# A change to a kernel

A Trainium2 kernel in Tile. Each change is traced through the code before it is run; then its result is given, and at the end why.

## The inputs

From the reference program:

~~~python
D_MODEL = 1024
BATCH = 1
SEQ = 128
DEPTH = 2
DEC_BATCH = 1
DEC_SEQ = 512
PAST_LEN = 128
GRID_W = 64
N_EVEN = (DEPTH + 1) // 2
N_ODD = DEPTH // 2
MIX_A = D_MODEL // 2
H_B = D_MODEL // 256
DH_B = 64
W_B = H_B * 2 * DH_B
H_C = D_MODEL // 128
DH_C = 64
W_C = H_C * DH_C
H_D = D_MODEL // 128
KV_D = H_D // 4
DH_D = 64
W_D = H_D * DH_D
MIX_WIDTH = MIX_A + W_B
IN_EVEN = 3 * MIX_A + 3 * W_B
IN_ODD = 3 * W_C + W_D + 2 * KV_D * DH_D
D_FF = 4 * D_MODEL
CONV_W = 3
NA_WIN_R = 8
NA_WIN_C = 16
SWA_WINDOW = 128
SWA_BLOCK = 128
Q_BLOCK = 128
DENSE_KEY_LIMIT = 2048
ROPE_BASE = 10000.0
EPS = 1e-6
NEG = -1e30
kernel_name = 'hybrid_diffusion_ctx_prefix_step'
_drawn_inputs = setup_inputs
def setup_inputs(seed: int = 0) -> dict:
    key = jax.random.key(seed)
    ks = iter(jax.random.split(key, 40))
    def nrm(shape, scale):
        return jax.random.normal(next(ks), shape, jnp.float32) * scale
    def gain(shape):
        return 1.0 + nrm(shape, 0.05)
    return {
        'x_prompt': nrm((BATCH, SEQ, D_MODEL), 1.0),
        'x_sample': nrm((DEC_BATCH, DEC_SEQ, D_MODEL), 1.0),
        'cache_diff_k': nrm((DEC_BATCH, N_EVEN, H_B, 2, PAST_LEN, DH_B), 1.0),
        'cache_diff_v': nrm((DEC_BATCH, N_EVEN, H_B, PAST_LEN, 2 * DH_B), 1.0),
        'cache_na_k': nrm((DEC_BATCH, N_ODD, H_C, PAST_LEN, DH_C), 1.0),
        'cache_na_v': nrm((DEC_BATCH, N_ODD, H_C, PAST_LEN, DH_C), 1.0),
        'cache_swa_k': nrm((DEC_BATCH, N_ODD, KV_D, PAST_LEN, DH_D), 1.0),
        'cache_swa_v': nrm((DEC_BATCH, N_ODD, KV_D, PAST_LEN, DH_D), 1.0),
        'c': nrm((DEC_BATCH, D_MODEL), 1.0),
        'c_ctx': nrm((D_MODEL,), 1.0),
        'mod_w': nrm((DEPTH, D_MODEL, 6 * D_MODEL), D_MODEL ** -0.5),
        'mod_b': nrm((DEPTH, 6 * D_MODEL), 0.02),
        'norm_mix_pre': gain((DEPTH, D_MODEL)),
        'norm_mix_post': gain((DEPTH, D_MODEL)),
        'norm_mlp_pre': gain((DEPTH, D_MODEL)),
        'norm_mlp_post': gain((DEPTH, D_MODEL)),
        'w_in_even': nrm((N_EVEN, D_MODEL, IN_EVEN), D_MODEL ** -0.5),
        'conv_w': nrm((N_EVEN, CONV_W, MIX_A), CONV_W ** -0.5),
        'lambda_q1': nrm((N_EVEN, DH_B), 0.1),
        'lambda_k1': nrm((N_EVEN, DH_B), 0.1),
        'lambda_q2': nrm((N_EVEN, DH_B), 0.1),
        'lambda_k2': nrm((N_EVEN, DH_B), 0.1),
        'subln': gain((N_EVEN, 2 * DH_B)),
        'w_in_odd': nrm((N_ODD, D_MODEL, IN_ODD), D_MODEL ** -0.5),
        'rpb': nrm((N_ODD, H_C, 2 * NA_WIN_R - 1, 2 * NA_WIN_C - 1), 0.1),
        'sink': nrm((N_ODD, H_D), 0.5),
        'w_out': nrm((DEPTH, MIX_WIDTH, D_MODEL), MIX_WIDTH ** -0.5),
        'mlp_w1': nrm((DEPTH, D_MODEL, D_FF), D_MODEL ** -0.5),
        'mlp_w2': nrm((DEPTH, D_FF, D_MODEL), D_FF ** -0.5),
    }
def setup_inputs(seed=0):
    import zlib
    import numpy as np
    out = dict(_drawn_inputs(seed))
    spreads = {}
    factors = {'lambda_q2': 8.0, 'lambda_k2': 7.97, 'subln': 18.305, 'rpb': 5.797, 'sink': 8.0}
    for name, (base, spread) in spreads.items():
        noise = np.random.default_rng([zlib.crc32(name.encode()), seed]).standard_normal(out[name].shape)
        drawn = base * np.exp(spread * noise) if base else spread * noise
        out[name] = jnp.asarray(drawn.astype(out[name].dtype))
    for name, factor in factors.items():
        out[name] = (out[name] * factor).astype(out[name].dtype)
    return out
~~~

## The kernel

This version passes the check below. Parts that the changes do not touch are left out, as marked.

~~~python
import math
from contextlib import ExitStack, contextmanager
from itertools import chain
import numpy as np
import concourse.bass as bass
import concourse.tile as tile
from concourse import mybir
from concourse.masks import make_identity
F32 = mybir.dt.float32
F32R = mybir.dt.float32r
AF = mybir.ActivationFunctionType
ALU = mybir.AluOpType
AX = mybir.AxisListType
PSUM = bass.MemoryType.PSUM
DRAM = bass.MemoryType.DRAM
P = 128
D = 1024
KC = 8
T = 640
NT = 5
NS = 4
HD = 64
EPS = 1e-6
NEG = -1e30
LAM_INIT = 0.8 - 0.6 * math.exp(-0.3 * 0)
GROUPS = ((0, 256), (256, 384))
DEEP = 3
N_PE = 2
X0 = 0
LOOK = 2
ROOT = 32.0
class Trunk:
    def __init__(self, ctx, tc, I, O):
        self.tc, self.nc, self.I, self.O = tc, tc.nc, I, O
        pool = lambda name, **k: ctx.enter_context(tc.tile_pool(name=name, **k))
        self.const = pool("const", bufs=1)
        self.rowp = pool("rowp", bufs=1)
        self.stats = pool("stats", bufs=10)
        self.small = pool("small", bufs=8)
        self.wpool = pool("w", bufs=1)
        self.s10 = pool("s10", bufs=10)
        self.shared = pool("shared", bufs=1)
        self.ps = pool("ps", bufs=1, space=PSUM)
        self.dram = pool("scratch", bufs=1, space=DRAM)
        self.n = self.turn = self.deep = 0
        self.begun = []
    def nm(self, s):
        self.n += 1
        return f"{s}_{self.n}"
    def slot(self, name, dt=F32, c=640):
        t = self.s10.tile([P, 4, c], dt, tag="s10", name=self.nm(name))
        return t
    SHARED = {"t2": (512, 4)}
    PHASES = {
        "first": ({"x0": (1024, 1), "acc1": (512, 4), "mw": (2048, 4), "ab": (8, 16)}, {"acc": (512, 2), "tp": (512, 2)}),
        "mix0": ({"ln": (1024, 3), "ck0": (512, 1), "v0": (768, 2), "e": (640, 4), "pT": (640, 3), "cb": (642, 1)}, {"big": (1024, 2)}),
        "mix1": ({"ln": (1024, 4), "cvs": (2048, 1), "e": (512, 3), "pT": (512, 2), "mask": (768, 1), "win": (384, 1), "bias": (1024, 2), "ckT": (512, 1)},
                 {"s": (512, 2), "pe": (512, 2)}),
        "wide": ({"ln": (1024, 4), "G": (1024, 2), "x": (1024, 3), "t3": (512, 6)}, {"tp": (512, 4)}),
    }
    @contextmanager
    def phase(self, name):
        sb, ps = self.PHASES[name]
        with self.tc.tile_pool(name=self.nm(name), bufs=1, reuse_waits="tile") as a, \
                self.tc.tile_pool(name=self.nm(name + "ps"), bufs=1, space=PSUM, reuse_waits="tile") as b:
            old = getattr(self, "cur", None)
            self.cur = (sb, ps, a, b)
            self.wide = name in ("first", "wide")
            yield
            self.cur = old
    def tk(self, name, w=1024, dt=F32, tag=None):
        sb, _, pool, _ = self.cur
        tag = tag or (name if name in sb else "t2" if w <= 512 else "ln")
        if tag in self.SHARED:
            sb, pool = self.SHARED, self.shared
        return pool.tile([P, w], dt, tag=tag, bufs=sb[tag][1], name=self.nm(name))
    def pp(self, tag):
        _, ps, _, pool = self.cur
        return pool.tile([P, ps[tag][0]], F32, tag=tag, bufs=ps[tag][1], name=self.nm(tag))
    def sm(self, name, w=8):
        return self.small.tile([P, w], F32, tag="sm", name=self.nm(name))
    def mm(self):
        self.turn += 1
        if self.wide:
            turn = self.turn % (3 + self.deep)
            if turn > 2:
                return self.pp("tp")
            if turn == 2:
                return self.po()
        return self.ps.tile([P, 512], F32, tag="mm", bufs=2, name=self.nm("mm"))
    def po(self):
        return self.ps.tile([P, 512], F32, tag="po", bufs=1, name=self.nm("po"))
    def pt(self):
        return self.ps.tile([P, 512], F32, tag="pt", name=self.nm("pt"))
    def constants(self):
        nc, I, c = self.nc, self.I, self.const
        self.ident = c.tile([P, P], F32, name="ident")
        make_identity(nc, self.ident)
        self.ones = c.tile([P, 1], F32, name="ones")
        nc.vector.memset(self.ones, 1.0)
        self.mhalf = c.tile([P, 8], F32, name="mhalf")
# ... lines 102 to 108 left out
        self.cols = c.tile([P, 93], F32, name="cols")
# ... lines 110 to 114 left out
        self.modb = c.tile([P, 96], F32, name="modbc")
# ... lines 116 to 120 left out
        self.silu = c.tile([P, 8, 2], F32, name="silu")
# ... lines 122 to 127 left out
        self.subl = c.tile([P, 1], F32, name="subl")
# ... lines 129 to 131 left out
        for li in range(2):
            for w in range(2):
                self.A[li, w] = c.tile([P, 2, 8], F32, name=f"A{li}{w}")
                self.B[li, w] = c.tile([P, 2, 8], F32, name=f"B{li}{w}")
        self.grow = self.dram.tile([8, 1024], F32, name="grow")
        self.xs = [self.dram.tile([T, D], F32, name=f"xs{i}") for i in range(3)]
        self.vs = self.dram.tile([512, 512], F32, name="vs")
        self.rp = self.dram.tile([8, 8, 63, 8], F32, name="rp")
        self.bw = self.dram.tile([8, 16, 8, 384], F32, name="bw")
    def late_constants(self):
        nc, I, c = self.nc, self.I, self.const
        self.cos = c.tile([P, 4, 64], F32, name="cos")
        nc.sync.dma_start(self.cos, I["cos"].rearrange("(j p) d -> p j d", p=P))
        self.sin = c.tile([P, 4, 64], F32, name="sin")
# ... lines 146 to 153 left out
        self.neglam = c.tile([P, 1], F32, name="neglam")
        nc.vector.tensor_tensor(self.neglam, d[:, 1:2], d[:, 0:1], ALU.subtract)
        nc.vector.tensor_scalar(self.neglam, self.neglam, -LAM_INIT, None, ALU.add)
        self.sinkb = c.tile([P, 8], F32, name="sinkb")
        nc.sync.dma_start(self.sinkb, I["sink"].to_broadcast([P, 8]))
        self.nsink = c.tile([P, 8], F32, name="nsink")
        nc.vector.tensor_scalar(self.nsink, self.sinkb, -1.0, None, ALU.mult)
    def raw(self):
        return self.wpool.tile([P, 2, 512], F32, tag="raw", bufs=3, name=self.nm("raw"))
    def unit(self, w, r0, cols, lo):
        nc = self.nc
        hl = self.wpool.tile([P, 2, 2, 512], F32R, tag="hl", bufs=4, name=self.nm("hl"))
        width = sum(n for _, n in cols)
        raw = self.raw()[:, :, :width]
        d = 0
        for c0, n in cols:
            nc.sync.dma_start(raw[:, :, d:d + n], w[r0:r0 + 256, c0:c0 + n].rearrange("(k p) n -> p k n", p=P))
            d += n
        hi = hl[:, 0, :, :width]
        nc.scalar.copy(hi, raw)
        eng = nc.vector if lo == "dve" else nc.gpsimd
        eng.tensor_tensor(hl[:, 1, :, :width], raw, hi.bitcast(F32), ALU.subtract)
        return hl
    def slab(self, w, r0, cols, lo="dve", nu=4):
        return [self.unit(w, r0 + u * 256, cols, lo) for u in range(nu)]
    def gemm_tok(self, units, lhi, llo, out, width=512):
        nc = self.nc
        nk = 2 * len(units)
        for kc in range(nk):
            u = units[kc // 2]
            hi, lo = u[:, 0, kc % 2, :width], u[:, 1, kc % 2, :width]
            nc.tensor.matmul(out, lhi(kc), hi, start=kc == 0, stop=False)
            nc.tensor.matmul(out, lhi(kc), lo, start=False, stop=False)
            nc.tensor.matmul(out, llo(kc), hi, start=False, stop=kc == nk - 1)
    def gemm_feat(self, units, m, rhi, rlo, out):
        nc = self.nc
        for kc in range(KC):
            u = units[kc // 2]
            hi = u[:, 0, kc % 2, m * P:(m + 1) * P]
            lo = u[:, 1, kc % 2, m * P:(m + 1) * P]
            nc.tensor.matmul(out, hi, rhi(kc), start=kc == 0, stop=False)
            nc.tensor.matmul(out, hi, rlo(kc), start=False, stop=False)
            nc.tensor.matmul(out, lo, rhi(kc), start=False, stop=kc == KC - 1)
    def background(self, jobs, n=1):
        for job in self.begun:
            job()
        self.begun = []
        for _ in range(n):
            if jobs:
                with self.tc.high_priority(-300):
                    self.begun.append(jobs.pop(0)())
    def weave(self, main, n_main, fill, n_fill):
        done = 0
        for i in range(n_main):
            while done * n_main < i * n_fill:
                next(fill)
                done += 1
            next(main)
        for _ in main:
            pass
        for _ in range(n_fill - done):
            next(fill)
    def mod_dest(self, li, vec, k0, ps, rows=None, out=None):
        nc = self.nc
        w, is_scale = vec // 3, vec % 3 == 1
        pv = ps.rearrange("p (k c) -> p c k", c=2)
        n = pv.shape[2]
        b = self.modb[:, li * 48 + vec * 8 + k0:][:, :n].unsqueeze(1).to_broadcast([P, 2, n])
        cs = slice(k0, k0 + n)
        t = self.sm("t", 2 * n).rearrange("p (c k) -> p c k", c=2)
        if vec % 3 == 2:
            nc.vector.tensor_tensor(t, pv, b, ALU.add)
            g = self.npost(li, w)[:, cs].unsqueeze(1).to_broadcast([P, 2, n])
            nc.vector.tensor_tensor(t, t, g, ALU.mult)
            nc.tensor.transpose(rows, t.rearrange("p c k -> p (c k)"), self.ident)
            row = self.rowp.tile([8, P], F32, tag="grow", name=self.nm("grow"))
# ... lines 230 to 243 left out
    def mod_acc(self, acc, w, kc, first):
        nc = self.nc
        for c in range(2):
            s = self.silu[:, kc, c:c + 1]
            if first:
                nc.vector.tensor_scalar(acc[:, c, :], w, s, None, ALU.mult)
            else:
                nc.vector.scalar_tensor_tensor(acc[:, c, :], w, s, acc[:, c, :], ALU.mult, ALU.add)
    def mod_load(self, k):
        nc = self.nc
        w = self.tk("mw", 2048).rearrange("p (k v n) -> p k v n", v=2, n=P)
        for v in (1, 0):
            c0 = v * 1024 + k * P
            nc.sync.dma_start(w[:, :, v, :], self.I["mod_w"][0][:, c0:c0 + P].rearrange("(k p) n -> p k n", p=P))
        return w.rearrange("p k v n -> p k (v n)")
    def mod_chunk(self, k, w):
        nc = self.nc
        p = self.pt() if k % 3 == 2 else self.pp("tp")
        acc = self.tk("acc1", 512).rearrange("p (c n) -> p c n", c=2)
        for kc in range(N_PE, KC):
            self.mod_acc(acc, w[:, kc, :], kc, kc == N_PE)
        out = []
        for v in (1, 0):
# ... lines 267 to 269 left out
            for c in range(2):
                nc.tensor.matmul(p[:, 2 * v + c:2 * v + c + 1], acc[:, c, v * P:(v + 1) * P], self.ones,
                                 start=N_PE == 0, stop=N_PE == 0 or c == 1)
            out.append(self.tk("ab", 2))
            self.mod_dest(0, v, k, p[:, 2 * v:2 * v + 2], out=out[-1].unsqueeze(2))
        return out
    def mod_slab(self, li, vec, half):
        nc = self.nc
        mw = self.I["mod_w"][li]
        c0 = vec * 1024 + half * 512
        acc = self.tk("acc").rearrange("p (c n) -> p c n", c=2)
        for u in range(4):
            r = self.tk("mraw").rearrange("p (k n) -> p k n", k=2)
            nc.sync.dma_start(r, mw[u * 256:(u + 1) * 256, c0:c0 + 512].rearrange("(k p) n -> p k n", p=P))
            for j in range(2):
                self.mod_acc(acc, r[:, j, :], 2 * u + j, u + j == 0)
        return lambda: self.mod_sum(li, vec, half, acc)
    def mod_sum(self, li, vec, half, acc):
        nc = self.nc
        p = self.mm()
        for k in range(4):
            for c in range(2):
                nc.tensor.matmul(p[:, 2 * k + c:2 * k + c + 1], acc[:, c, k * P:(k + 1) * P], self.ones,
                                 start=True, stop=True)
        self.mod_dest(li, vec, half * 4, p[:, 0:8], p[:8, P:2 * P])
    def rstd(self, ss):
        nc = self.nc
        nc.gpsimd.tensor_scalar(ss[:, 0:1], ss[:, 0:1], ss[:, 1:2], D * EPS, ALU.add, ALU.add)
        nc.gpsimd.tensor_tensor(ss[:, 0:1], ss[:, 0:1], self.mhalf[:, :1], ALU.pow)
        return ss[:, 0:1]
    def new_h(self, name="h"):
        return [[self.slot(name + "hi", F32R) for _ in range(2)], [self.slot(name + "lo", F32R) for _ in range(2)]]
    def square_sum(self, x, ss, junk):
        self.nc.scalar.activation(junk, x, AF.Square, accum_out=ss)
    def normed_T(self, x, junk):
# ... lines 305 to 309 left out
        nc.vector.tensor_scalar(x, x, self.rstd(ss), None, ALU.mult)
        out = []
        for n in range(2):
            p = self.pp("tp")
            for k in range(4):
                nc.tensor.transpose(p[:, k * P:(k + 1) * P], x[:, n * 512 + k * P:n * 512 + (k + 1) * P], self.ident)
            out.append(p.rearrange("p (k n) -> p k n", n=P))
        return out
    def split(self, hi, lo, v, eng=None):
        self.nc.scalar.copy(hi, v)
        (eng or self.nc.vector).tensor_tensor(lo, v, hi.bitcast(F32), ALU.subtract)
    def pre_norm(self, x, t, li, w, H):
        nc = self.nc
        cond = 0 if t < NS else 1
        A, B = self.A[li, w][:, cond, :], self.B[li, w][:, cond, :]
        cs = slice(t * P, (t + 1) * P)
        vs = [self.tk("v", 512, tag="t3") for _ in range(2)]
        for g, p in enumerate(self.normed_T(x, vs)):
            v = vs[g].rearrange("p (k n) -> p k n", n=P)
            for j in range(4):
                k = 4 * g + j
                if g:
                    nc.scalar.activation(v[:, j], p[:, j], AF.Identity, bias=B[:, k:k + 1], scale=A[:, k:k + 1])
                else:
                    nc.vector.tensor_scalar(v[:, j], p[:, j], A[:, k:k + 1], B[:, k:k + 1], ALU.mult, ALU.add)
            self.split(H[0][g][:, :, cs], H[1][g][:, :, cs], v)
    def load_gates(self, gi):
        G = []
        for c in range(2):
            g = self.tk("G")
            self.nc.sync.dma_start(g, self.grow[gi * 2 + c:gi * 2 + c + 1, :].to_broadcast([P, D]))
            G.append(g)
        return G
    def x_in(self, stage, t):
        if stage < 0:
            return self.I["x_sample"][t * P:(t + 1) * P, :] if t < NS else self.I["x_prompt"]
        return self.xs[stage][t * P:(t + 1) * P, :]
    def gate_first(self, Y0, t, G):
        ss = self.stats.tile([P, 2], F32, tag="yss", name=self.nm("yss"))
        self.square_sum(Y0[:, t, :], ss[:, 0:1], self.tk("junk", 512, tag="t3"))
        self.nc.gpsimd.tensor_tensor(Y0[:, t, :], Y0[:, t, :], G[0 if t < NS else 1][:, 0:512], ALU.mult)
        return ss
    def post_norm(self, y0, y1, ss, t, stage, G):
        nc = self.nc
        x = self.tk("x")
        nc.sync.dma_start(x, self.x_in(stage - 1, t))
        yg = self.tk("yg", 512, tag="t3")
        self.square_sum(y1, ss[:, 1:2], yg)
        nc.vector.tensor_tensor(yg, y1, G[0 if t < NS else 1][:, 512:], ALU.mult)
        r = self.rstd(ss)
        for n, y in enumerate((y0, yg)):
            c = slice(n * 512, (n + 1) * 512)
            nc.vector.scalar_tensor_tensor(x[:, c], y, r, x[:, c], ALU.mult, ALU.add)
        if stage < 3:
            nc.sync.dma_start(self.xs[stage][t * P:(t + 1) * P, :], x)
        else:
            out = self.O["y_sample"][t * P:(t + 1) * P, :] if t < NS else self.O["y_prompt"]
            nc.sync.dma_start(out, x)
        return x
    def new_y(self):
        return [self.s10.tile([P, 5, 512], F32, tag="s10", name=self.nm("yacc")) for _ in range(2)]
    def mlp(self, li, H, jobs, after):
        nc, I = self.nc, self.I
        Y = self.new_y()
        rhs = lambda part, c0, n: (lambda kc: H[part][kc // 4][:, kc % 4, c0:c0 + n])
        for b in range(4):
            self.deep = DEEP if b < 3 else 0
            F = self.new_h("f")
            for s in range(2):
                units = self.slab(I["mlp_w1"][li], 0, ((b * 1024 + s * 512, 512),), lo="dve" if b else "pool")
                for c0, n in GROUPS:
                    for m in range(4):
                        p = self.mm()
                        self.gemm_feat(units, m, rhs(0, c0, n), rhs(1, c0, n), p[:, :n])
                        q = self.tk("r", 384, tag="t3")[:, :n]
                        nc.scalar.activation(q, p[:, :n], AF.Relu)
                        hi = F[0][s][:, m, c0:c0 + n]
# ... lines 387 to 389 left out
                if b:
                    self.background(jobs)
            for n in range(2):
                units = self.slab(I["mlp_w2"][li], b * 1024, ((n * 512, 512),))
                for t in range(NT):
                    p = self.mm()
                    ap = lambda part: (lambda kc: F[part][kc // 4][:, kc % 4, t * P:(t + 1) * P])
                    self.gemm_tok(units, ap(0), ap(1), p)
                    if b == 0:
                        nc.scalar.copy(Y[n][:, t, :], p)
                    else:
                        nc.vector.tensor_tensor(Y[n][:, t, :], Y[n][:, t, :], p, ALU.add)
                    if b == 3 and n == 1:
                        after(Y, ss, G, t)
                if b == 3 and n == 0:
                    G = self.load_gates(li * 2 + 1)
                    ss = [self.gate_first(Y[0], t, G) for t in range(NT)]
                elif 0 < b < 3:
                    self.background(jobs)
            if b == 3:
                assert not jobs and not self.begun
    def w_out(self, li, n, gs, y, sink, lo="dve"):
        units = []
        for g in gs:
            units += self.slab(self.I["w_out"][li], g * 512, ((n * 512, 512),), lo=lo, nu=2)
        for t in range(NT):
            at = lambda part: (lambda kc: y[gs[kc // 4] * 4 + kc % 4][part][:, t * P:(t + 1) * P])
            p = self.mm()
            self.gemm_tok(units, at(0), at(1), p)
            sink(p, t)
            yield
    def w_out_part(self, li, gs, y, Y, first):
        nc = self.nc
        def sink(p, t):
            if first:
                nc.scalar.copy(Y[:, t, :], p)
            else:
                nc.vector.tensor_tensor(Y[:, t, :], Y[:, t, :], p, ALU.add)
        return self.w_out(li, 0, gs, y, sink)
    def new_y0(self):
        return self.s10.tile([P, 5, 512], F32, tag="s10", name=self.nm("yacc"))
    def rope(self, p, t, nh, out, eng=None):
        nc = self.nc
        eng = eng or nc.vector
        w = nh * 64
        a = self.tk("ra", w)
        b = self.tk("rb", w)
        cb = self.cos[:, t, :].unsqueeze(1).to_broadcast([P, nh, 64])
        eng.tensor_tensor(a.rearrange("p (h d) -> p h d", d=64), p.rearrange("p (h d) -> p h d", d=64), cb, ALU.mult)
        v5 = lambda ap, s: ap.rearrange("p (h x s q) -> p h x s q", x=2, s=2, q=16)[:, :, :, s, :]
        sv = self.sin[:, t, :].rearrange("p (x s q) -> p x s q", x=2, s=2)
        for s in range(2):
            sb = sv[:, :, s, :].unsqueeze(1).to_broadcast([P, nh, 2, 16])
            eng.tensor_tensor(v5(b, s), v5(p, 1 - s), sb, ALU.mult)
        if len(out.shape) == 4:
            a, b = (v.rearrange("p (g j d) -> p g j d", g=out.shape[1], d=64) for v in (a, b))
        nc.gpsimd.tensor_tensor(out, a, b, ALU.add)
    def transpose4(self, src, n=4, p=None):
        p = self.pt() if p is None else p
        for k in range(n):
            self.nc.tensor.transpose(p[:, k * P:(k + 1) * P], src[:, k * P:(k + 1) * P], self.ident)
        return p[:, :n * P].rearrange("p (k n) -> p k n", n=P)
    def new_head(self, h):
        nc, I = self.nc, self.I
        k = self.s10.tile([P, 2304], F32R, tag="s10", name=self.nm("k0"))
        v = self.tk("v0", 768).rearrange("p (t d) -> p t d", d=P)
        nc.sync.dma_start(v[:, 5, :], I["cache_diff_v"][h])
        return dict(h=h, q=self.qS[:, h % 2].rearrange("p (m n) -> p m n", m=2),
                    kA=k[:, 0:1536].rearrange("p (m n) -> p m n", m=2), kl=k[:, 1536:], v=v, qk={})
    def spread_q(self, x, q):
        for m in range(2):
            own, other = slice(64 * m, 64 * m + 64), slice(64 - 64 * m, 128 - 64 * m)
            self.nc.scalar.mul(q[m][own], x[own], 0.125)
            self.nc.vector.scalar_tensor_tensor(q[m][other], x[own], 0.125, q[m][own].bitcast(F32), ALU.mult, ALU.subtract)
    def spread_k(self, x, kA, kl):
        for m in range(2):
            own, other = slice(64 * m, 64 * m + 64), slice(64 - 64 * m, 128 - 64 * m)
            self.nc.gpsimd.tensor_copy(kA[m][own], x[own])
            self.nc.scalar.copy(kA[m][other], x[own])
            self.nc.vector.tensor_tensor(kl[own], x[own], kA[m][own].bitcast(F32), ALU.subtract)
    def stack(self, hd, t0, n, p):
        w = (n + 2) * P
        x = self.tk("qkT", w, tag="t2" if hd["h"] else "ln")
        self.nc.scalar.copy(x, p[:, 0:w])
        cq = slice(t0 * P, (t0 + n) * P)
        ck = slice(t0 * P, (t0 + 2) * P)
        self.spread_q(x[:, 0:n * P], [hd["q"][:, m, cq] for m in range(2)])
        self.spread_k(x[:, n * P:], [hd["kA"][:, m, ck] for m in range(2)], hd["kl"][:, ck])
    def head_evac(self, hd, t, p):
        nc, O, h = self.nc, self.O, hd["h"]
# ... lines 480 to 482 left out
        if t < NS:
            x = self.tk("qkr", 256, tag="t2" if h else "ln")
            nc.scalar.copy(x, p[:, 0:256])
            self.rope(x, t, 4, qk, nc.gpsimd)
            if t % 2 == 0:
                return
            a = hd["qk"][t - 1]
            src = (a[:, 0:P], qk[:, 0:P], a[:, P:], qk[:, P:])
        else:
            nc.scalar.copy(qk, p[:, 0:256])
            nc.sync.dma_start(O["new_diff_k"][h].rearrange("m t d -> t m d"), qk[:, P:].rearrange("p (m d) -> p m d", d=64))
            nc.sync.dma_start(O["new_diff_v"][h], hd["v"][:, t, :])
            src = (qk[:, 0:P], self.ck0[:, h * P:(h + 1) * P], qk[:, P:])
        pt = self.pt()
        for i, x in enumerate(src):
            nc.tensor.transpose(pt[:, i * P:(i + 1) * P], x, self.ident)
        self.stack(hd, t - t % 2, len(src) - 2, pt)
    def head_cols(self, h):
        return tuple((1536 + 512 * i + P * h, P) for i in range(3))
    def qkv_head(self, H, h, out):
        units = self.slab(self.I["w_in_even"], 0, self.head_cols(h), lo="pool")
        lhs = lambda part, t: (lambda kc: H[part][kc // 4][:, kc % 4, t * P:(t + 1) * P])
        hd = self.new_head(h)
        out.append(hd)
        for t in range(NT):
            p = self.mm()
            self.gemm_tok(units, lhs(0, t), lhs(1, t), p[:, :384], width=384)
            self.head_evac(hd, t, p)
            yield
    def start(self):
        nc = self.nc
        self.constants()
        H = self.new_h()
        xT = [self.slot("xT") for _ in range(2)]
        xt = []
        for _ in range(2):
            s = self.s10.tile([P, 2, D], F32, tag="s10", name=self.nm("x0"))
            xt += [s[:, 0, :], s[:, 1, :]]
        xt.append(self.tk("x0"))
        for t in range(NT):
            nc.sync.dma_start(xt[t], self.x_in(-1, t))
            if t == X0:
                w0 = self.mod_load(0)
        for t in range(NT):
            cs = slice(t * P, (t + 1) * P)
            p = self.normed_T(xt[t], [self.tk("junk", 512) for _ in range(2)])
            nc.scalar.copy(xT[0][:, :, cs], p[0])
            nc.scalar.copy(xT[1][:, :, cs], p[1])
        ps = [self.mm() if t < 3 else self.pp("acc") for t in range(NT)]
        ab = [self.mod_chunk(0, w0)]
        for k in range(KC):
            while len(ab) < min(KC, k + LOOK + 1):
                ab.append(self.mod_chunk(len(ab), self.mod_load(len(ab))))
            A, B = ab[k]
            hi, lo = (H[i][k // 4][:, k % 4, :] for i in range(2))
            for c, cs in enumerate((slice(0, 512), slice(512, 640))):
                v = xT[k // 4][:, k % 4, cs]
                nc.scalar.activation(v, v, AF.Identity, bias=B[:, c:c + 1], scale=A[:, c:c + 1])
            self.split(hi, lo, xT[k // 4][:, k % 4, :], nc.gpsimd)
            if k % 2 == 0:
                u = self.unit(self.I["w_in_even"], k * P, self.head_cols(0), "pool")
            for t in range(NT):
                cs = slice(t * P, (t + 1) * P)
                first, last = k == 0, k == KC - 1
                nc.tensor.matmul(ps[t][:, :384], hi[:, cs], u[:, 0, k % 2, :384], start=first, stop=False)
                nc.tensor.matmul(ps[t][:, :384], hi[:, cs], u[:, 1, k % 2, :384], start=False, stop=False)
                nc.tensor.matmul(ps[t][:, :384], lo[:, cs], u[:, 0, k % 2, :384], start=False, stop=last)
        self.late_constants()
        return H, ps
    def mixer0(self, H, jobs):
        nc = self.nc
        yB = [self.slot("yB", F32R) for _ in range(2)]
        out, heads = [], [self.head0]
        conv = self.conv_branch(H, jobs, out)
        for h in range(4):
            fill, n = (chain(self.qkv_head(H, h + 1, heads), conv), 5) if h < 3 else (conv, 0)
            n += (8, 4, 4, 13)[h]
            self.weave(self.diff_attn(heads[h], yB), 6, fill, n)
            if h < 3:
                self.background(jobs)
        yA, Y0 = out
        return [(y[0][:, k, :], y[1][:, k, :]) for y in (yA, yB) for k in range(4)], Y0
    def conv_branch(self, H, jobs, out):
        nc, w = self.nc, self.I["w_in_even"]
        u = self.slot("u", c=644)
        for b in (0, 513, 514, 643):
            nc.gpsimd.memset(u[:, :, b:b + 1], 0.0)
        rhs = lambda part, c0, n: (lambda kc: H[part][kc // 4][:, kc % 4, c0:c0 + n])
        for which, half in ((2, 0), (2, 1), (1, 0), (1, 1), (0, 0), (0, 1)):
            units = self.slab(w, 0, ((which * 512 + half * 256, 256),), lo="pool")
            self.background(jobs, half)
            for m in (2 * half, 2 * half + 1):
                if which == 0:
                    cb = self.tk("cb", 642)
                    nc.vector.tensor_scalar(cb, u[:, m, 0:642], self.convw[:, m:m + 1], None, ALU.mult)
                    for k in (1, 2):
                        nc.vector.scalar_tensor_tensor(cb, u[:, m, k:k + 642], self.convw[:, 4 * k + m:4 * k + m + 1],
                                                       cb, ALU.mult, ALU.add)
                for c0, n in GROUPS:
                    p = self.mm()
                    self.gemm_feat(units, m % 2, rhs(0, c0, n), rhs(1, c0, n), p[:, :n])
                    parts = ((0, 256, 0),) if c0 == 0 else ((256, 256, 0), (512, 128, 2))
                    for s0, ln, off in parts:
                        pv = p[:, s0 - c0:s0 - c0 + ln]
                        uv = u[:, m, 1 + s0 + off:1 + s0 + off + ln]
                        if which == 2:
                            nc.scalar.copy(uv, pv)
                        elif which == 1:
                            nc.vector.tensor_tensor(uv, pv, uv, ALU.mult)
                        else:
                            nc.vector.tensor_tensor(u[:, m, s0:s0 + ln], pv, cb[:, s0 + off:s0 + off + ln], ALU.mult)
                    if which or m < 3 or c0 == 0:
                        yield
        yA = [self.slot("yA", F32R) for _ in range(2)]
# ... lines 597 to 600 left out
        yield from self.w_out_part(0, (0,), [(yA[0][:, k, :], yA[1][:, k, :]) for k in range(4)], out[1], True)
    def diff_attn(self, hd, yB):
        nc = self.nc
        h, q, kA, kl, v = (hd[n] for n in ("h", "q", "kA", "kl", "v"))
        l = self.sm("l", 10).rearrange("p (m t) -> p m t", m=2)
        y = self.tk("y0", 640, tag="e")
        o = self.po()
        for t in (4, 0, 1, 2, 3):
            lat = t < NS
            cs = slice(t * P, (t + 1) * P)
            pr = []
            for m in range(2):
                own = slice(64 * m, 64 * m + 64)
                s = self.pp("big")
                segs = ((0, 384, 128), (384, 640, 512)) if lat else ((512, 768, 0),)
                for k0, k1, d in segs:
                    nc.tensor.matmul(s[:, d:d + k1 - k0], q[:, m, cs], kA[:, m, k0:k1], start=True, stop=False)
                    nc.tensor.matmul(s[:, d:d + k1 - k0], q[own, m, cs], kl[own, k0:k1], start=False, stop=True)
                if m == 0:
                    po = o[:, cs] if lat else s[:, 512:640]
                s = s[:, 128:768] if lat else s[:, 128:256]
                nk = 640 if lat else 128
                nx = self.sm("nx", 1)
                nc.vector.tensor_reduce(nx, s, AX.X, ALU.max, negate=True)
                e = self.tk("e", nk)
                nc.scalar.activation(e, s, AF.Exp, bias=nx, accum_out=l[:, m, t:t + 1])
                pr.append(e)
            rc = self.sm("rc", 1)
            nc.vector.reciprocal(rc, l[:, 1, t:t + 1])
            nc.vector.scalar_tensor_tensor(rc, l[:, 0, t:t + 1], self.neglam, rc, ALU.mult, ALU.mult)
            nc.vector.scalar_tensor_tensor(pr[0], pr[1], rc, pr[0], ALU.mult, ALU.add)
            pd = self.tk("pT", nk).rearrange("p (c n) -> p c n", n=P)
            nc.scalar.copy(pd[:, 0:min(4, nk // P), :], self.transpose4(pr[0], min(4, nk // P)))
            if lat:
                nc.vector.tensor_copy(pd[:, 4:5, :], self.transpose4(pr[0][:, 512:640], 1))
            order = (0, 1, 2, 3, 5) if lat else (4,)
            for i, c in enumerate(order):
                nc.tensor.matmul(po, pd[:, i, :], v[:, c, :], start=i == 0, stop=i == len(order) - 1)
            if not lat:
                nc.scalar.copy(y[:, 512:640], po)
            yield
        r0 = self.sm("r0", 5)
        nc.vector.reciprocal(r0, l[:, 0, :])
        ss = self.sm("ss", 5)
        for t in range(NT):
            src = o[:, t * P:(t + 1) * P] if t < NS else y[:, 512:640]
            nc.scalar.activation(self.tk("junk", P), src, AF.Square, scale=r0[:, t:t + 1], accum_out=ss[:, t:t + 1])
        nc.gpsimd.tensor_scalar(ss, ss, 1.0 / P, EPS, ALU.mult, ALU.add)
        nc.gpsimd.tensor_tensor(ss, ss, self.mhalf[:, :5], ALU.pow)
        nc.vector.tensor_tensor(ss, ss, r0, ALU.mult)
        y3 = y.rearrange("p (t d) -> p t d", d=P)
        nc.vector.tensor_tensor(y3[:, 0:4, :], o.rearrange("p (t d) -> p t d", d=P),
                                ss[:, 0:4].unsqueeze(2).to_broadcast([P, 4, P]), ALU.mult)
        nc.vector.tensor_scalar(y3[:, 4, :], y3[:, 4, :], ss[:, 4:5], None, ALU.mult)
        for c0, n in ((0, 4), (512, 1)):
            p = self.transpose4(y[:, c0:], n).rearrange("p k n -> p (k n)")
            hi, lo = (yB[i][:, h, c0:c0 + n * P] for i in range(2))
            nc.scalar.activation(hi, p, AF.Copy, scale=self.subl)
            nc.vector.scalar_tensor_tensor(lo, p, self.subl, hi.bitcast(F32), ALU.mult, ALU.subtract)
        yield
    def mixer1(self, H, jobs):
        nc, I, O = self.nc, self.I, self.O
        w = I["w_in_odd"]
        lhs = lambda part, t: (lambda kc: H[part][kc // 4][:, kc % 4, t * P:(t + 1) * P])
        rhs = lambda part, c0, n: (lambda kc: H[part][kc // 4][:, kc % 4, c0:c0 + n])
        dk = self.s10.tile([P, 2304], F32R, tag="s10", name="dk")
        dkA, dkl = dk[:, 0:1536].rearrange("p (g n) -> p g n", g=2), dk[:, 1536:]
        pk = self.tk("pk", 384, F32R, tag="win")
        pkA, pkl = pk[:, 0:256].rearrange("p (g n) -> p g n", g=2), pk[:, 256:]
        dv = self.tk("dv", 768, tag="bias").rearrange("p (k n) -> p k n", n=P)
        dkx = self.tk("dkx", 128, tag="e")
        nc.sync.dma_start(dkx.rearrange("p (g d) -> p g d", d=64), I["cache_swa_k"].rearrange("g t d -> t g d"))
        self.swam = self.tk("swam", 640, tag="mask")
        nc.sync.dma_start(self.swam, I["swa_mask"])
        self.swam2 = self.tk("swam2", 512, tag="ckT")
        nc.sync.dma_start(self.swam2, I["swa_mask2"])
        nc.sync.dma_start(dv[:, 5, :].rearrange("p (g d) -> p g d", d=64), I["cache_swa_v"].rearrange("g t d -> t g d"))
        units = self.slab(w, 0, ((2048, 256),), lo="pool")
        self.background(jobs)
        k1 = {5: dkx}
        for t in (4, 0, 1, 2, 3):
            p = self.mm()
            self.gemm_tok(units, lhs(0, t), lhs(1, t), p[:, :256], width=256)
            nc.scalar.copy(dv[:, t, :], p[:, 128:256])
            k1[t] = self.tk("k1", 128)
            if t < NS:
                self.rope(p[:, 0:128], t, 2, k1[t])
                if t % 2 == 0:
                    continue
                src = (k1[t - 1], k1[t])
            else:
                nc.scalar.copy(k1[t], p[:, 0:128])
                nc.sync.dma_start(O["new_swa_k"].rearrange("g t d -> t g d"), k1[t].rearrange("p (g d) -> p g d", d=64))
                nc.sync.dma_start(O["new_swa_v"].rearrange("g t d -> t g d"),
                                  dv[:, t, :].rearrange("p (g d) -> p g d", d=64))
                src = (dkx, k1[t])
            pt = self.pt()
            for i, x in enumerate(src):
                nc.tensor.transpose(pt[:, i * P:(i + 1) * P], x, self.ident)
            x = self.tk("kx", 256)
            nc.scalar.copy(x, pt[:, 0:256])
            if t < NS:
                ck = slice(t * P, (t + 2) * P)
                self.spread_k(x, [dkA[:, g, ck] for g in range(2)], dkl[:, ck])
            else:
                self.spread_k(x[:, P:], [pkA[:, g, :] for g in range(2)], pkl)
                self.spread_k(x[:, 0:P], [dkA[:, g, 0:P] for g in range(2)], dkl[:, 0:P])
                nc.scalar.copy(dkA[:, :, 640:768], dkA[:, :, 0:P].bitcast(F32))
                nc.scalar.copy(dkl[:, 640:768], dkl[:, 0:P].bitcast(F32))
        dq = [self.slot("dq", F32R) for _ in range(2)]
        def q_tiles():
            units = self.slab(w, 0, ((1536, 512),), lo="pool")
            self.background(jobs)
            for t in range(NT):
                p = self.mm()
                self.gemm_tok(units, lhs(0, t), lhs(1, t), p)
                q = self.tk("q", 512)
                qp = q.rearrange("p (j g d) -> p g j d", g=2, d=64)
                if t < NS:
                    self.rope(p, t, 8, qp)
                else:
                    nc.scalar.copy(qp, p.rearrange("p (g j d) -> p g j d", g=2, d=64))
                x = self.tk("qT", 512).rearrange("p (j n) -> p j n", n=P)
                nc.scalar.copy(x, self.transpose4(q))
                self.spread_q(x, [dq[g][:, :, t * P:(t + 1) * P] for g in range(2)])
                yield
        def v_tiles():
            units = self.slab(w, 0, ((1024, 512),), lo="pool")
            self.background(jobs)
            for t in range(NT):
                p = self.mm()
                self.gemm_tok(units, lhs(0, t), lhs(1, t), p)
                if t < NS:
                    vt = self.tk("vt", 512)
                    nc.scalar.copy(vt, p)
                    nc.sync.dma_start(self.vs[t * P:(t + 1) * P, :], vt)
                else:
                    nc.scalar.copy(cv[:, 4, :], p)
                    nc.sync.dma_start(O["new_na_v"].rearrange("h t d -> t h d"),
                                      cv[:, 4, :].rearrange("p (h d) -> p h d", d=64))
# ... lines 741 to 745 left out
        cv = self.s10.tile([P, 5, 512], F32, tag="s10", name="cv")
        cvs = self.tk("cvs", 2048).rearrange("p (j n) -> p j n", j=4)
        nc.sync.dma_start(cvs[:, 3, :].rearrange("p (h d) -> p h d", d=64), I["cache_na_v"].rearrange("h t d -> t h d"))
        fill = chain(qg, v_tiles())
        for t in range(NT):
            self.weave(self.swa_attn(t, dq, (dkA, dkl, pkA, pkl), dv, yD), 8, fill, (2, 2, 2, 1, 1)[t])
        ckT = self.tk("ckT", 512).rearrange("p (k n) -> p k n", n=P)
        ckx = self.tk("ckx", 512, tag="e")
        nc.sync.dma_start(ckx.rearrange("p (h d) -> p h d", d=64), I["cache_na_k"].rearrange("h t d -> t h d"))
        nc.scalar.copy(ckT, self.transpose4(ckx))
        vv = self.vs.rearrange("(r c) f -> c r f", r=8)
        for j in range(4):
            nc.sync.dma_start(cv[:, j, :], vv[16 * j:16 * j + 16])
        for j in range(3):
            nc.sync.dma_start(cvs[:, j, :], vv[16 * j + 8:16 * j + 24])
        mask = self.tk("mask", 768).rearrange("p (a n) -> p a n", a=3)
        nc.sync.dma_start(mask, I["na_mask"])
        qT, kT = self.slot("cq"), self.slot("ck")
        def qk_groups(hc):
            units = self.slab(w, 0, ((128 * hc, 128), (512 + 128 * hc, 128)), lo="pool")
            self.background(jobs)
            for c0, n in GROUPS:
                for m, (dst, sc) in enumerate(((qT[:, hc, :], 0.125), (kT[:, hc, :], 1.0))):
                    p = self.mm()
                    self.gemm_feat(units, m, rhs(0, c0, n), rhs(1, c0, n), p[:, :n])
                    perm = dst[:, 0:512].rearrange("p (c r) -> p r c", r=8)
# ... lines 772 to 797 left out
    def transpose4_cols(self, kT):
        p = self.pt()
        for k in range(4):
            self.nc.tensor.transpose(p[:, k * P:(k + 1) * P], kT[:, k, 512:640], self.ident)
        return p.rearrange("p (k n) -> p k n", n=P)
    def rpb_prep(self):
        nc = self.nc
        tab = self.tk("rpb", 945)[:8].rearrange("p (x s) -> p x s", s=15)
        nc.sync.dma_start(tab, self.I["rpb_t"])
        for r in range(8):
            nc.sync.dma_start(self.rp[:, r], tab[:, :, 7 - r:15 - r])
        for c in range(16):
            nc.sync.dma_start(self.bw[:, c], self.rp[:, :, 15 - c:63 - c, :].rearrange("h r x s -> h r (x s)"))
    def softmax(self, s, bias, nk, init, nx, l):
        nc = self.nc
        e = self.tk("e", nk)
        if bias is not None:
            nc.vector.tensor_tensor_reduce(e, s, bias, -1.0, init, ALU.add, ALU.min, nx)
            nc.scalar.activation(e, e, AF.Exp, bias=nx, scale=-1.0, accum_out=l)
        else:
            nc.vector.tensor_reduce(nx, s, AX.X, ALU.max, negate=True)
            nc.scalar.activation(e, s, AF.Exp, bias=nx, accum_out=l)
        return e
    def p_times_v(self, e, nk, vals, o, evac):
        nc = self.nc
        n = nk // P
        pT = self.tk("pT", nk).rearrange("p (c n) -> p c n", n=P)
        evac(pT, self.transpose4(e, n, self.pp("pe")))
        for c in range(n):
            nc.tensor.matmul(o, pT[:, c, :], vals[c], start=c == 0, stop=c == n - 1)
    def na_prompt(self, qT, kT, cv, yC):
# ... lines 829 to 845 left out
        for k in range(4):
            self.split(yC[k][0][:, 512:640], yC[k][1][:, 512:640], p[:, k])
    def na_pair(self, hc, qT, kT, ckT, cv, cvs, yC, mask):
        nc = self.nc
        bias = []
# ... lines 851 to 886 left out
        hi, lo = (a[:, 0:512].rearrange("p (r c) -> p c r", r=8) for a in yC)
        self.split(hi, lo, pt)
    def swa_attn(self, t, dq, keys, dv, yD):
        nc = self.nc
        dkA, dkl, pkA, pkl = keys
# ... lines 892 to 894 left out
        mask = self.swam2 if t in (0, 3) else self.swam
# ... lines 896 to 921 left out
    def run(self):
        jobs = lambda li, vecs: [lambda v=v, h=h: self.mod_slab(li, v, h) for v in vecs for h in range(2)]
        with self.phase("first"):
            H, ps = self.start()
            self.qS = self.s10.tile([P, 2, 1280], F32R, tag="s10", name="qS")
# ... lines 927 to 935 left out
        with self.phase("wide"):
            H = self.rest(0, y, Y0, todo, jobs(0, (5,)) + jobs(1, (1, 0, 2)))
# ... lines 938 to 942 left out
    def rest(self, li, y, Y0, todo, jobs):
        nc = self.nc
        H = self.new_h()
        def after(p, t):
            self.pre_norm(self.post_norm(Y0[:, t, :], p, ss[t], t, li * 2, G), t, li, 1, H)
# ... lines 948 to 951 left out
        G = self.load_gates(li * 2)
# ... lines 953 to 959 left out
        def after_mlp(Y, ss, G, t):
            x = self.post_norm(Y[0][:, t, :], Y[1][:, t, :], ss[t], t, li * 2 + 1, G)
            if li == 0:
                self.pre_norm(x, t, 1, 0, Hn)
        self.mlp(li, H, jobs, after_mlp)
        return Hn if li == 0 else None
def build(tc, I, O):
    with ExitStack() as ctx:
        Trunk(ctx, tc, I, O).run()
_OUTS = {
# ... lines 970 to 1026 left out
def kernel(**inputs):
    import concourse.bacc as bacc
    from concourse.bass_utils import run_bass_kernel_spmd
    nc = bacc.Bacc("TRN2", target_bir_lowering=False, num_devices=1)
    arrays = _layout(inputs)
    I = {k: nc.dram_tensor(k, a.shape, mybir.dt.from_np(a.dtype), kind="ExternalInput").ap() for k, a in arrays.items()}
    O = {k: nc.dram_tensor(k, s, F32, kind="ExternalOutput").ap() for k, s in _OUTS.items()}
    with tile.TileContext(nc, schedule_with_timeline_sim=True) as tc:
        build(tc, I, O)
    r = run_bass_kernel_spmd(nc, [arrays], core_ids=[0]).results[0]
    lead = {"y_prompt": (1,), "y_sample": (1,)}
    return tuple(np.asarray(r[k]).reshape(lead.get(k, (1, 1)) + s) for k, s in _OUTS.items())
~~~

## The check

Each version is built for the chip and then run in the instruction-level simulator with its race detector on. The run must end, and the outputs must be finite and agree with the reference within bounds. A version can fail by a data race, a semaphore race, a deadlock, NaN or inf, wrong values, a read of memory that it has not written, or a refusal by the build. The simulator fills memory that was never written with NaN and refuses most reads of bytes that still belong to an earlier tile. Tile gives a tile its slot at its first write; tiles of one tag take their slots in the order in which the code first writes them, while other ready work may be reordered; a deadlock over slots is found when the kernel is built. The race detector takes semaphore waits and drains, with what follows from them, as order. Queue order serves between TensorE's matmuls and transposes, except in the row-tile case below; on another engine it does not order a compute instruction's write after an earlier compute instruction's read, whatever the distance. It also counts as data races, when nothing orders them, two engines on one PSUM bank and 32-partition quadrant, reads included; two matmuls from different row tiles of one tiling mode into one bank and quadrant; and two Pool instructions in which different Q7 cores both read or both write the same 16 partitions, the cores being counted from each operand's start partition. A wait on an engine's compute instruction covers its earlier compute instructions. Most reads of SBUF or PSUM bytes last written under another tensor's name are refused, padding included.

## Change 1, to the kernel above

~~~diff
--- before.py
+++ after.py
@@ -25,6 +25,8 @@
 LAM_INIT = 0.8 - 0.6 * math.exp(-0.3 * 0)
 GROUPS = ((0, 256), (256, 384))
 DEEP = 3
+LATE = 1
+ACT_EVAC = 1
 N_PE = 2
 X0 = 0
 LOOK = 2
@@ -50,13 +52,13 @@
     def slot(self, name, dt=F32, c=640):
         t = self.s10.tile([P, 4, c], dt, tag="s10", name=self.nm(name))
         return t
-    SHARED = {"t2": (512, 4)}
+    SHARED = {"t2": (512, 5)}
     PHASES = {
         "first": ({"x0": (1024, 1), "acc1": (512, 4), "mw": (2048, 4), "ab": (8, 16)}, {"acc": (512, 2), "tp": (512, 2)}),
         "mix0": ({"ln": (1024, 3), "ck0": (512, 1), "v0": (768, 2), "e": (640, 4), "pT": (640, 3), "cb": (642, 1)}, {"big": (1024, 2)}),
-        "mix1": ({"ln": (1024, 4), "cvs": (2048, 1), "e": (512, 3), "pT": (512, 2), "mask": (768, 1), "win": (384, 1), "bias": (1024, 2), "ckT": (512, 1)},
+        "mix1": ({"ln": (1024, 3), "cvs": (2048, 1), "e": (512, 3), "pT": (512, 2), "mask": (768, 1), "win": (384, 1), "bias": (1024, 2), "ckT": (512, 1)},
                  {"s": (512, 2), "pe": (512, 2)}),
-        "wide": ({"ln": (1024, 4), "G": (1024, 2), "x": (1024, 3), "t3": (512, 6)}, {"tp": (512, 4)}),
+        "wide": ({"ln": (1024, 3), "G": (1024, 2), "x": (1024, 3), "t3": (512, 6)}, {"tp": (512, 4)}),
     }
     @contextmanager
     def phase(self, name):
@@ -202,10 +204,10 @@
             if jobs:
                 with self.tc.high_priority(-300):
                     self.begun.append(jobs.pop(0)())
-    def weave(self, main, n_main, fill, n_fill):
+    def weave(self, main, n_main, fill, n_fill, late=0):
         done = 0
         for i in range(n_main):
-            while done * n_main < i * n_fill:
+            while done * (n_main + late) < i * n_fill:
                 next(fill)
                 done += 1
             next(main)
@@ -328,7 +330,7 @@
             v = vs[g].rearrange("p (k n) -> p k n", n=P)
             for j in range(4):
                 k = 4 * g + j
-                if g:
+                if g or ACT_EVAC:
                     nc.scalar.activation(v[:, j], p[:, j], AF.Identity, bias=B[:, k:k + 1], scale=A[:, k:k + 1])
                 else:
                     nc.vector.tensor_scalar(v[:, j], p[:, j], A[:, k:k + 1], B[:, k:k + 1], ALU.mult, ALU.add)
@@ -355,7 +357,8 @@
         nc.sync.dma_start(x, self.x_in(stage - 1, t))
         yg = self.tk("yg", 512, tag="t3")
         self.square_sum(y1, ss[:, 1:2], yg)
-        nc.vector.tensor_tensor(yg, y1, G[0 if t < NS else 1][:, 512:], ALU.mult)
+        eng = nc.gpsimd if stage % 2 else nc.vector
+        eng.tensor_tensor(yg, y1, G[0 if t < NS else 1][:, 512:], ALU.mult)
         r = self.rstd(ss)
         for n, y in enumerate((y0, yg)):
             c = slice(n * 512, (n + 1) * 512)
@@ -557,7 +560,7 @@
         for h in range(4):
             fill, n = (chain(self.qkv_head(H, h + 1, heads), conv), 5) if h < 3 else (conv, 0)
             n += (8, 4, 4, 13)[h]
-            self.weave(self.diff_attn(heads[h], yB), 6, fill, n)
+            self.weave(self.diff_attn(heads[h], yB), 6, fill, n, LATE)
             if h < 3:
                 self.background(jobs)
         yA, Y0 = out
@@ -663,6 +666,13 @@
         w = I["w_in_odd"]
         lhs = lambda part, t: (lambda kc: H[part][kc // 4][:, kc % 4, t * P:(t + 1) * P])
         rhs = lambda part, c0, n: (lambda kc: H[part][kc // 4][:, kc % 4, c0:c0 + n])
+        units = self.slab(w, 0, ((2048, 256),), lo="pool")
+        raw = []
+        for t in range(NT):
+            p = self.mm()
+            self.gemm_tok(units, lhs(0, t), lhs(1, t), p[:, :256], width=256)
+            raw.append(self.tk("kv", 256, tag="t2"))
+            nc.scalar.copy(raw[t], p[:, 0:256])
         dk = self.s10.tile([P, 2304], F32R, tag="s10", name="dk")
         dkA, dkl = dk[:, 0:1536].rearrange("p (g n) -> p g n", g=2), dk[:, 1536:]
         pk = self.tk("pk", 384, F32R, tag="win")
@@ -675,25 +685,21 @@
         self.swam2 = self.tk("swam2", 512, tag="ckT")
         nc.sync.dma_start(self.swam2, I["swa_mask2"])
         nc.sync.dma_start(dv[:, 5, :].rearrange("p (g d) -> p g d", d=64), I["cache_swa_v"].rearrange("g t d -> t g d"))
-        units = self.slab(w, 0, ((2048, 256),), lo="pool")
-        self.background(jobs)
         k1 = {5: dkx}
-        for t in (4, 0, 1, 2, 3):
-            p = self.mm()
-            self.gemm_tok(units, lhs(0, t), lhs(1, t), p[:, :256], width=256)
-            nc.scalar.copy(dv[:, t, :], p[:, 128:256])
-            k1[t] = self.tk("k1", 128)
+        for t in range(NT):
+            kv = raw[t]
+            nc.scalar.copy(dv[:, t, :], kv[:, 128:256])
             if t < NS:
-                self.rope(p[:, 0:128], t, 2, k1[t])
+                k1[t] = self.tk("k1", 128)
+                self.rope(kv[:, 0:128], t, 2, k1[t], nc.gpsimd)
                 if t % 2 == 0:
                     continue
                 src = (k1[t - 1], k1[t])
             else:
-                nc.scalar.copy(k1[t], p[:, 0:128])
-                nc.sync.dma_start(O["new_swa_k"].rearrange("g t d -> t g d"), k1[t].rearrange("p (g d) -> p g d", d=64))
+                nc.sync.dma_start(O["new_swa_k"].rearrange("g t d -> t g d"), kv[:, 0:128].rearrange("p (g d) -> p g d", d=64))
                 nc.sync.dma_start(O["new_swa_v"].rearrange("g t d -> t g d"),
-                                  dv[:, t, :].rearrange("p (g d) -> p g d", d=64))
-                src = (dkx, k1[t])
+                                  kv[:, 128:256].rearrange("p (g d) -> p g d", d=64))
+                src = (dkx, kv[:, 0:128])
             pt = self.pt()
             for i, x in enumerate(src):
                 nc.tensor.transpose(pt[:, i * P:(i + 1) * P], x, self.ident)
~~~

### Trace

1. The hunks, in order.
- Constants `LATE = 1`, `ACT_EVAC = 1`.
- Tag `t2` goes from 4 to 5 slots; `ln` goes from 4 to 3 slots in `mix1` and `wide`.
- `weave` gains `late`; the fill condition becomes `done * (n_main + late) < i * n_fill`.
- `pre_norm`: group `g = 0` is evacuated from its `tp` PSUM tile by ScalarE instead of VectorE.
- `post_norm`: the product `yg = y1 * G` moves to GpSimd for odd `stage`.
- `mixer0` passes `LATE` to `weave`.
- `mixer1`: the slab and five `gemm_tok` calls move to the top; each result is copied from an `mm` bank to a new tile `kv` of tag `t2`, kept in `raw`.
- `mixer1`: one `self.background(jobs)` is removed; the loop runs `t = 0..4`, reads `kv`, ropes on GpSimd, and stores `new_swa_k`, `new_swa_v` from `kv`.

2. Space. `t2` is sized to 512 fp32, so a fifth slot adds 2 KiB per partition in `shared`, for every phase. `mix1` and `wide` each give back a 4 KiB `ln` slot. `first` and `mix0` grow by 2 KiB; their totals cannot be formed, as parts of `constants`, `late_constants` and `run` are left out.

3. `weave` with `n_main = 6`, `late = 1`. For h = 0, n = 13: i = 1 gives done = 2 (14 ≥ 13), i = 3 gives done = 6 (42 ≥ 39), i = 5 gives done = 10 (70 ≥ 65); the tail `range(n_fill - done)` adds 3. The total stays 13. For n = 9, i = 5 gives done = 7 and the tail adds 2. Are the five `qkv_head` steps finished before the next `diff_attn`? They come first in the chain and all n steps run inside the call, so `heads[h + 1]` is complete. Only the interleaving moves.

4. `pre_norm`. ScalarE reads `p[:, j]` in PSUM and writes `v` in SBUF, fp32, with `[P, 1]` bias and scale from `B` and `A`; ScalarE has a PSUM read port. The arithmetic `p * A + B` equals the VectorE form. `vs[g]` was the junk target of `normed_T` (those lines are left out); Tile places the waits between the accessors of that tile.

5. `post_norm`: is `y1` in PSUM when GpSimd reads it? `after` passes `stage = li * 2`, 0 or 2, with `y1 = p`, a PSUM tile: even, so VectorE. `after_mlp` passes `li * 2 + 1`, 1 or 3, with `y1 = Y[1][:, t, :]` from `new_y`, an `s10` tile in SBUF. `G` and `yg` are SBUF too, and all start at partition 0. GpSimd never meets PSUM here.

6. `ln` at 3 slots in `wide`. In `mod_slab`, `tk("acc")` and `tk("mraw")` have width 1024 and fall to `ln`. `acc` lives until `mod_sum`, and `background` runs the begun jobs before it starts new ones, so one `acc` is held and four `mraw` tiles rotate through two slots, each read by VectorE `mod_acc` without needing another slot once `acc` has its own. That rotation makes progress. Parts of `na_pair`, `na_prompt` and `swa_attn` are left out.

7. The removed `background(jobs)` only starts a `mod_slab` job later; whether `jobs` still drains depends on `rest`, which is partly left out.

8. Operands of the new `rope`: `kv`, `ra`, `rb`, `cos`, `sin` are SBUF tiles from partition 0, legal for GpSimd. `raw[t]` is written over all 256 columns by `nc.scalar.copy(raw[t], p[:, 0:256])` before any read. Columns 0:128 hold K and 128:256 hold V, as in `p`.

9. The `t2` budget in `mixer1`. `tk` picks `"t2" if w <= 512` for a name absent from the phase's table. The `mix1` table has no `kv`, `k1`, `ra`, `rb` or `kx`, so all five use `t2`, which has 5 slots. A slot is taken at first write, and first writes of a tag follow code order. The order is now:
- kv0, kv1, kv2, kv3, kv4 (first loop),
- t = 0: ra0, rb0, k1[0] (written last, by `nc.gpsimd.tensor_tensor(out, a, b, ALU.add)`),
- t = 1: ra1, rb1, k1[1], kx; and so on to t = 4.

After the first loop, kv0 to kv4 hold all 5 slots. Any `t2` tile from earlier phases must have been released by then.

10. Which slot can ra0 take? A tile is released after all its accessors.
- kv0 is read by the `dv[:, 0, :]` copy, which can run, and by `eng.tensor_tensor(a..., p..., cb, ALU.mult)`, which is the first write of ra0 itself, and by the two writes of rb0. kv0 stays held until ra0 and rb0 have slots.
- kv1, kv2, kv3 are read by the writes of ra1/rb1, ra2/rb2, ra3/rb3, all behind ra0 in the tag's order.
- kv4 is read by the `dv[:, 4, :]` copy, the two output DMAs, and `nc.tensor.transpose(pt[:, P:2 * P], kv[:, 0:128], self.ident)`. None of these writes a `t2` tile. The transpose writes a tile of tag `pt`.

11. Can kv4 be released early? The `pt` tile for t = 4 is of tag `pt`, one slot in `ps` (`bufs=1`). In code order it is first written after the `pt` tiles of t = 1 and t = 3, since the loop now runs `range(NT)` and not `(4, 0, 1, 2, 3)`. The t = 1 tile is first written by the transpose of `k1[0]`, which needs ra0 and rb0. So kv4 waits on pt(t=4), which waits on pt(t=1), which waits on k1[0], which waits on ra0, which waits on a free `t2` slot. The cycle is closed.

12. Suppose the order on `pt` did not bind and kv4 also got through. Then ra0 takes the one freed slot; kv0 to kv3 and ra0 fill 5. rb0 is next in the tag and needs a slot. ra0 is released only after the add that reads `a` and `b`; kv0 only after rb0 is written; kv1 to kv3 only after later tiles. No slot frees. The demand at t = 0 is kv0 to kv3 plus ra0 and rb0, six tiles, and k1[0] follows, against 5 slots. In the passing code the source of `rope` was the PSUM tile `p`, so t = 1 held at most k1[0], ra1, rb1, k1[1]: 4, which agrees with the former `"t2": (512, 4)`.

13. The rest of the loop, briefly. `ck = slice(t * P, (t + 2) * P)` gives 128:384 and 384:640, and t = 4 fills 0:128 and then 640:768 of `dkA`, `dkl`; these ranges are disjoint, so the new order of t leaves the values alone. `dv` gets chunks 0 to 4 from `kv` and chunk 5 from the DMA.

14. Weighing. The engine moves in steps 4, 5 and 8 are legal, and `weave` keeps its counts. The `t2` cycle of steps 10 to 12 rests on printed lines only and holds on every schedule; a deadlock over slots is found when the kernel is built, before any simulation. An SBUF overflow from the 2 KiB of step 2 is possible but not shown, and the job count of step 7 is undecided. The forecast is a slot deadlock on `t2` at the first `rope` of `mixer1`.

Verdict before the run: it deadlocks (chance of passing: 4 in 100).

### Result

The version deadlocked.

~~~text
DeadlockException: Deadlock detected!
Tile mm_1216_8216 (needed by I-8217, InstMatmult from kernel.py::187) is waiting for a slot of tag 'mm' of pool 'ps' (bufs=2); all of that tag's slots are held by mm_1194_8107, mm_1200_8150.
Tile ra_1162_7986 (needed by I-7988, InstTensorTensor from kernel.py::441) is waiting for a slot of tag 't2' of pool 'shared' (bufs=5); all of that tag's slots are held by kv_1147_7864, kv_1149_7891, kv_1151_7918, kv_1153_7945, kv_1155_7972.
Tile mask_1437_9214 (needed by I-9215, InstDMACopy from kernel.py::768) is waiting for a slot of tag 'mask' of pool 'mix1_1136' (bufs=1); all of that tag's slots are held by swam_1159_7979.
Tile bias_1463_9396 (needed by I-9397, InstMemset from kernel.py::861) is waiting for a slot of tag 'bias' of pool 'mix1_1136' (bufs=2); all of that tag's slots are held by bias_1461_9388, dv_1157_7976.
Tile hl_1285_8546 (needed by I-8549, InstTensorCopy from kernel.py::175) is waiting for a slot of tag 'hl' of pool 'w' (bufs=4); all of that tag's slots are held by hl_1181_8062, hl_1183_8067, hl_1185_8072, hl_1187_8077.
Tile raw_1292_8562 (needed by I-8563, InstDMACopy from kernel.py::172) is waiting for a slot of tag 'raw' of pool 'w' (bufs=3); all of that tag's slots are held by raw_1286_8547, raw_1288_8552, raw_1290_8557.
Tile acc_1450_9254 (needed by I-9257, InstTensorScalarPtr from kernel.py::251) is waiting for a slot of tag 'ln' of pool 'mix1_1136' (bufs=3); all of that tag's slots are held by acc_1189_8082, acc_1295_8578, mraw_1451_9255.
If the tiles on a line above must be live at the same time, raise bufs= for their tag or give some of them another tag.
  line 1040, in kernel: with tile.TileContext(nc, schedule_with_timeline_sim=True) as tc:
~~~

## Trying a fix

Steps 9 to 12 found it: the message has `ra_1162_7986` waiting on `t2` (bufs=5), all held by kv_1147 to kv_1155. The five `kv` results need storage outside `t2`; `cvs` is 2048 wide, stands idle until later, and holds 5 × 256 = 1280.

~~~diff
--- before.py
+++ after.py
@@ -668,10 +668,9 @@
         rhs = lambda part, c0, n: (lambda kc: H[part][kc // 4][:, kc % 4, c0:c0 + n])
         units = self.slab(w, 0, ((2048, 256),), lo="pool")
-        raw = []
+        raw = self.tk("kv", 1280, tag="cvs").rearrange("p (t n) -> p t n", n=256)
         for t in range(NT):
             p = self.mm()
             self.gemm_tok(units, lhs(0, t), lhs(1, t), p[:, :256], width=256)
-            raw.append(self.tk("kv", 256, tag="t2"))
-            nc.scalar.copy(raw[t], p[:, 0:256])
+            nc.scalar.copy(raw[:, t, :], p[:, 0:256])
         dk = self.s10.tile([P, 2304], F32R, tag="s10", name="dk")
         dkA, dkl = dk[:, 0:1536].rearrange("p (g n) -> p g n", g=2), dk[:, 1536:]
@@ -688,5 +687,5 @@
         k1 = {5: dkx}
         for t in range(NT):
-            kv = raw[t]
+            kv = raw[:, t, :]
             nc.scalar.copy(dv[:, t, :], kv[:, 128:256])
             if t < NS:
~~~

The `t2` peak falls to `k1[0]`, `ra`, `rb`, `k1[1]` plus `kx`, within 5. The later `cvs` load waits for the last `kv` reader, and no such reader needs that load. No space is added: `mix1` with `t2` goes from 56.5 to 54.5 KiB. The other waits in the message look like consequences. The main risk is `ln` at 3 slots. Chance of passing: 77 in 100.

The patched version passed the check.

The run confirms that the wait on `t2` is gone and that the message's other waits were its consequences; the patched version was not run on a chip. The patch cures the fault and keeps the hoisted GEMMs. One `kv` tile frees only after its last reader, so the `cvs` load waits longer, and `cvs` lies in the phase's pool, not `shared`. "need storage outside `t2`" is too strong: more `t2` slots would also end the wait, if SBUF has the space.

## Why change 1 failed

Tile gives a slot at a tile's first write and keeps code order within a tag. This rule comes from the check's description.

Before the change `rope` read the PSUM tile `p`, so its source took no `t2` slot, and `t2` held at most 4 tiles.

The cycle comes from the count of slots together with the order of first writes: the five `kv` tiles fill `t2`, and `kv0` is freed only after `ra0` and `rb0` have been written.

On a chip. The build stops while the instructions are being ordered, so no program exists and nothing reaches a chip.

The trace in hindsight. Steps 9 to 12 decided it; the message names the `ra` tile and five `kv` holders they predicted.

Step 6 is false in "so one `acc` is held": calling the begun job first does not free its slot. In `mix1` the message shows two held, `acc_1189_8082` and `acc_1295_8578`.

Steps 2, 4, 6 and 7 rested on left-out lines. The message lists no `pt` wait, but it shows the fifth `kv` tile still held, as step 11 says.

The trace named no second fault. Its doubts in steps 2, 6 and 7 close: the patched version keeps `t2` at 5, `ln` at 3 and the removed `background(jobs)`, and passes.

To carry over. When a producer loop is hoisted so that all its tiles are live at once, count them against their tag's slots, and add the tiles that the consumer's helpers (here `ra` and `rb`) draw from the same tag before the first one can be released.
